# A change to a kernel

A Trainium2 kernel in raw Bass. Each change is traced through the code before it is run; then its result is given, and at the end why.

## The inputs

From the reference program:

~~~python
D_MODEL = 1024
BATCH = 1
SEQ = 128
DEPTH = 1
DEC_BATCH = 1
DEC_SEQ = 128
PAST_LEN = 128
GRID_W = 64
HEAD_DIM = 64
ATT_HEADS = 8
ATT_KV_HEADS = 2
ATT_WIDTH = ATT_HEADS * HEAD_DIM
KV_WIDTH = ATT_KV_HEADS * HEAD_DIM
RW_HEADS = 4
RW_WIDTH = RW_HEADS * HEAD_DIM
RW_DECAY_LORA = 64
RW_AAA_LORA = 64
RW_GATE_LORA = 128
RW_GN_EPS = 64e-5
HG_HEADS = 4
HG_WIDTH = HG_HEADS * HEAD_DIM
HG_CHUNK = 32
HG_F_MIN = 1e-6
MIX_WIDTH = ATT_WIDTH + RW_WIDTH + HG_WIDTH
IN_SIZES = (ATT_WIDTH, KV_WIDTH, KV_WIDTH, RW_WIDTH, RW_WIDTH, RW_WIDTH, 2 * RW_DECAY_LORA, 2 * RW_AAA_LORA, RW_GATE_LORA, HG_WIDTH, 2 * HG_WIDTH, HG_WIDTH, HG_WIDTH)
IN_WIDTH = ATT_WIDTH + 2 * KV_WIDTH + 3 * RW_WIDTH + 2 * RW_DECAY_LORA + 2 * RW_AAA_LORA + RW_GATE_LORA + 5 * HG_WIDTH
N_EXPERTS = 32
TOP_K = 4
EXPERT_FF = D_MODEL
SWIGLU_LIMIT = 7.0
SWIGLU_ALPHA = 1.702
MOE_BLOCK = 128
Q_BLOCK = 128
ROPE_THETA = 10000.0
NORM_EPS = 1e-6
~~~

The reference program's inputs, by name, type and shape:

~~~text
x_prompt: float32 [1, 128, 1024]
x_sample: float32 [1, 128, 1024]
cache_att_k: float32 [1, 1, 2, 128, 64]
cache_att_v: float32 [1, 1, 2, 128, 64]
state_rwkv: float32 [1, 1, 2, 4, 64, 64]
state_hgrn: float32 [1, 1, 2, 4, 64, 64]
c: float32 [1, 1024]
c_ctx: float32 [1024]
w_mod: float32 [1, 1024, 6144]
b_mod: float32 [1, 6144]
norm_mix_g: float32 [1, 1024]
norm_ffn_g: float32 [1, 1024]
w_in: float32 [1, 1024, 3200]
w_out: float32 [1, 1024, 1024]
att_qnorm_g: float32 [1, 64]
att_knorm_g: float32 [1, 64]
rw_w0: float32 [1, 2, 256]
rw_w2: float32 [1, 2, 64, 256]
rw_a0: float32 [1, 2, 256]
rw_a2: float32 [1, 2, 64, 256]
rw_g2: float32 [1, 128, 256]
rw_kk: float32 [1, 256]
rw_ka: float32 [1, 256]
rw_rk: float32 [1, 4, 64]
rw_gn_g: float32 [1, 256]
rw_gn_b: float32 [1, 256]
hg_lb: float32 [1, 2, 256]
hg_norm_g: float32 [1, 64]
router_w: float32 [1, 1024, 32]
router_b: float32 [1, 32]
moe_w_gu: float32 [1, 32, 1024, 2048]
moe_b_gu: float32 [1, 32, 2048]
moe_w_down: float32 [1, 32, 1024, 1024]
moe_b_down: float32 [1, 32, 1024]
final_norm_g: float32 [1024]
~~~

## The kernel

This version passes the check below. Parts that the changes do not touch are left out, as marked.

~~~python
from contextlib import ExitStack
import math
import numpy as np
import concourse.bass as bass
from concourse import mybir
F32 = mybir.dt.float32
I32 = mybir.dt.int32
U32 = mybir.dt.uint32
ALU = mybir.AluOpType
ACT = mybir.ActivationFunctionType
AX = mybir.AxisListType
P = 128
D = 1024
KC = D // P
DH = 64
FF = 1024
NE = 32
TOPK = 4
CAP = 64
NBATCH = 2 * P // CAP
EPS = 1e-6
# ... lines 22 to 24 left out
AQ, AK, AV, RR, RK, RV, RWD, RAD, RGD, HQ, HF, HI, HG, IN_W = (
# ... lines 26 to 29 left out
ROT = 6
# ... lines 31 to 36 left out
for kind, k, slot in FRONT:
# ... lines 38 to 56 left out
def constants():
# ... lines 58 to 66 left out
    for d in range(2):
        before = (r < t) if d == 0 else (r > t)
# ... lines 69 to 101 left out
def psum_jobs():
    jobs = [("cT",), ("modT",)]
    jobs += [("xT", s, h) for s in range(2) for h in range(2)]
    def halves(s):
        return [("rw_cum", s, 0), ("rw_cum", s, 1), ("rw_half", s)] + ([("rw_s0T", s)] if s else [])
# ... lines 107 to 114 left out
    def hg_exp(s, u):
        return [("hg_E", s, u, 0), ("hg_E", s, u, 1)]
# ... lines 117 to 124 stand in the diff
    jobs += [("rw_W", 0, 2)] + halves(1) + hg_rows(0)
    jobs += [("rw_W", 0, 3)] + hg_exp(0, 0) + hg_exp(0, 1)
# ... lines 127 to 133 left out
    jobs += [("rw_W", 1, 4)] + hg_exp(1, 1) + [("at_PT", 1, i) for i in range(4)]
    jobs += [("rw_W", 1, 5)] + hg_att(1, 0) + hg_exp(1, 2) + hg_att(1, 1) + [("mixT", 0, 0), ("mixT", 0, 1)] + hg_exp(1, 3)
# ... lines 136 to 143 stand in the diff
    with ExitStack() as ctx:
        def sb(name, shape, dt=F32):
            return ctx.enter_context(nc.sbuf_tensor(name, shape, dt))
        sems = {}
        def sem(name):
            if name not in sems:
                sems[name] = ctx.enter_context(nc.semaphore(name))
            return sems[name]
        ring = sb("ring", [P, NSLOT, SLOT])
        const = sb("const_sb", [P, CONST_W])
        param = sb("param_sb", [P, PARAM_W])
        proj = sb("proj", [P, 2, IN_W])
        hT_t = sb("hT", [P, 2 * D])
        h_t = sb("h_nat", [P, 2 * D])
        mix = sb("mix", [P, 2, D])
        x = sb("x_res", [P, 2, D])
        mod_sb = sb("mod_sb", [P, 3, 512])
        small = sb("small", [P, 256])
        router_w = sb("router_w_sb", [P, KC, NE])
# ... lines 163 to 168 stand in the diff
        def C(name):
            lo, hi = CONST[name]
            return const[:, lo:hi]
        def Pm(name):
            lo, hi = PARAM[name]
            return param[:, lo:hi]
        ident, ones, eye = C("ident"), C("ones"), C("eye")
# ... lines 176 to 178 left out
        def carve(base, items):
            offs, w = layout(items)
            assert w <= base.shape[1], (w, base.shape)
            return {n: base[:, lo:hi] for n, (lo, hi) in offs.items()}
# ... lines 183 to 189 left out
        early = carve(keep["TL"], [("c", P), ("csig", P), ("g_col", KC), ("sq", D), ("modT", 512), ("s1", 2 * KC)])
# ... lines 191 to 194 left out
        TL = [keep["TL"].rearrange("p (d x n) -> p d x n", d=2, x=4), param[:, 0:2 * D].rearrange("p (d x n) -> p d x n", d=2, x=4)]
# ... lines 196 to 204 left out
        X, Y, W = (at[n].rearrange("p (d n t) -> p d n t", d=2, n=4) for n in ("X", "Y", "W"))
# ... lines 206 to 218 left out
        flat = proj[:, :, :].rearrange("p s n -> p (s n)")
        gate1 = param[:, 0:2 * D].rearrange("p (s n) -> p s n", s=2)
        scale2, shift2, gate2 = proj[:, :, RR:RR + D], h, mix
# ... lines 222 to 232 stand in the diff
                                          ("as", 20), ("mx", 4), ("sum", 8)])
        idx8 = sel_e["idx8"].bitcast(U32).rearrange("p (s k) -> p s k", s=2)
        count_i = sel_e["cnt_i"].bitcast(I32)
# ... lines 236 to 248 stand in the diff
        PER = dict(rw_E=2, rw_TL=4, rw_eye=2, rw_X0=1, rw_Y0=1, rw_Xsum=5, rw_Ysum=6, rw_Wsb=5, rw_Xsb=4, rw_Ysb=5, rw_R1=1,
                   rw_u1=1, rw_Rsb=4, rw_usb=4, rw_o_sb=2, hg_sig=1, hg_f=1, hg_pre=1, hg_logf=1, hg_E_sb=4, hg_qL=4, hg_attD=4,
                   at_qk=1, at_P=2, at_shift=2)
        def open_bank(pe, *name):
            k = jobs[name]
            if k >= ROT:
                pe.wait_ge(free[k % ROT], k // ROT)
            return bank[k % ROT]
        def filled(ins, *name):
            ins.then_inc(full[jobs[name] % ROT], 1)
        def take(eng, *name):
            k = jobs[name]
            eng.wait_ge(full[k % ROT], k // ROT + 1)
            return bank[k % ROT]
        def done(ins, *name):
            ins.then_inc(free[jobs[name] % ROT], 1)
        def after(eng, *name):
            eng.wait_ge(free[jobs[name] % ROT], jobs[name] // ROT + 1)
        class Steps:
            def __init__(self, eng, name):
                self.eng, self.sem, self.n = eng, sem(name), 0
            def __call__(self, ins):
# ... lines 271 to 286 stand in the diff
        w_out = a["w_out"][0].rearrange("(c p) n -> p c n", p=P)
        @block.sync
        def _(sp):
            def ring_load(slot, src):
                n = src.shape[1] * src.shape[2]
                sp.dma_start(ring[:, slot, 0:n].rearrange("p (c n) -> p c n", c=src.shape[1]), src).then_inc(ring_full[slot], 16)
            def expert_rows(e, j):
                w, part = (a["moe_w_gu"], j // 2) if j < 4 else (a["moe_w_down"], j - 4)
                if isinstance(e, int):
                    rows = w[0, e].rearrange("(h p c) n -> h p (c n)", h=2, c=4)[part]
# ... lines 297 to 299 left out
            def expert_load(e, j, slot):
                sp.dma_start(ring[:, slot, :], expert_rows(e, j)).then_inc(ring_full[slot], 16)
            def second_load(j, kc):
                sp.dma_start(second[j][kc], expert_rows(1, j)[:, 2048 * kc:2048 * kc + 2048]).then_inc(sem(f"second_in{j}{kc}"), 16)
            def spread(dst, lo, s, name):
                sp.dma_start(dst, rows_dram[s, lo:lo + D].unsqueeze(0).to_broadcast([P, D])).then_inc(sem(name), 16)
            for kind, k, slot in FRONT:
                if kind == "mod0":
                    ring_load(slot, w_mod[:, 2 * k:2 * k + 2, 0:2048])
                if kind == "in":
                    if k < 2:
                        sp.wait_ge(sem("mod_used"), 1 + k)
                    else:
                        name = ("proj", k - 2, 1)
                        sp.wait_ge(full[jobs[name] % ROT], jobs[name] // ROT + 1)
                    lo, w = PIECES[k]
                    ring_load(slot, w_in[:, :, lo:lo + w])
                if kind == "mod":
                    sp.wait_ge(sem("mod_used"), 3 + k)
                    g, j = 1 + k // 4, k % 4
                    ring_load(slot, w_mod[:, 2 * j:2 * j + 2, 2048 * g:2048 * (g + 1)])
            for g in (1, 2):
                sp.wait_ge(sem("mod_sb"), g + 1)
# ... lines 323 to 325 left out
            sp.wait_ge(sem("rows_out"), 64)
            sp.wait_ge(sem("state_out"), 16)
            ring_load(3, w_out[:, 4:8, :])
            sp.wait_ge(sem("at_done"), 1)
            sp.wait_ge(sem("cache_out"), 32)
            ring_load(4, w_out[:, 0:4, :])
            sp.wait_ge(free[jobs["rw_T", 1, 1, 1] % ROT], jobs["rw_T", 1, 1, 1] // ROT + 1)
            for s in range(2):
                spread(gate1[:, s, :], 2 * D, s, "gate1_in")
            sp.wait_ge(sem("hg_done"), 1)
            sp.wait_ge(sem("hg_out"), 16)
            expert_load(0, 0, 0)
            expert_load(0, 1, 1)
            sp.wait_ge(full[jobs["rw_y", 1] % ROT], jobs["rw_y", 1] // ROT + 1)
            for s, name in enumerate(("x_prompt", "x_sample")):
                sp.dma_start(x[:, s, :], a[name][0]).then_inc(sem("x_again"), 16)
            for s in range(2):
                spread(shift2[:, s, :], 3 * D, s, "mod2_in")
            sp.wait_ge(sem("mixed"), 2)
            for s in range(2):
                spread(scale2[:, s, :], 4 * D, s, "mod2_in")
            sp.dma_start(ffn_g, a["norm_ffn_g"][0].unsqueeze(0).to_broadcast([P, D])).then_inc(sem("mod2_in"), 16)
# ... lines 348 to 351 left out
            sp.wait_ge(full[jobs["out", 1, 1] % ROT], jobs["out", 1, 1] // ROT + 1)
            expert_load(0, 3, 3)
# ... lines 354 to 362 stand in the diff
                expert_load(1, j, SECOND[j])
            with sp.Fori(2, NE) as e:
                for j, slot in enumerate(LATER):
                    sp.wait_ge(ring_used[slot], loads(slot, e) - 1)
                    expert_load(e, j, slot)
            sp.wait_ge(sem("counted"), 1)
            need = sp.value_load(count_i[0:1, 0:1])
            with sp.If(need > CAP):
                with sp.Fori(1, NBATCH) as b:
                    with sp.Fori(0, NE) as e:
                        for j, slot in enumerate(LATER):
                            sp.wait_ge(ring_used[slot], loads(slot, b * NE + e) - 1)
                            expert_load(e, j, slot)
            sp.wait_ge(sem("y_ready"), 1)
            sp.dma_start(a["y_prompt"][0], h[:, 0, :]).then_inc(sem("y_out"), 16)
            sp.wait_ge(sem("y_ready"), 2)
            sp.dma_start(a["y_sample"][0][:, 0:512], h[:, 1, 0:512]).then_inc(sem("y_out"), 16)
            sp.wait_ge(sem("y_last"), 1)
            sp.dma_start(a["y_sample"][0][:, 512:D], h[:, 1, 512:D]).then_inc(sem("y_out"), 16)
            sp.wait_ge(sem("y_out"), 48)
        @block.gpsimd
        def _(pool):
            pool.wait_ge(sem("zeroed"), 1)
            bsrc = a["b_mod"][0].rearrange("(g q n) -> q g n", g=3, q=4)
            for s in range(2):
                pool.dma_start(mod_sb[s:s + 97:32], bsrc).then_inc(sem("bmod_in"), 16)
            slot, times = FRONT_AT["in", 1]
            pool.wait_ge(ring_full[slot], 16 * times)
            pool.dma_start(Pm("kk"), a["rw_kk"][0].unsqueeze(0).to_broadcast([P, 256])).then_inc(sem("kk_in"), 16)
            slot, times = FRONT_AT["in", 2]
            pool.wait_ge(ring_full[slot], 16 * times)
            for name, src in (
# ... lines 395 to 400 left out
                pool.dma_start(Pm(name), src.unsqueeze(0).to_broadcast([P, n])).then_inc(sem("param_in"), 16)
# ... lines 402 to 415 left out
            pool.dma_start(router_w[:, :, :], a["router_w"][0].rearrange("(c p) e -> p c e", p=P)).then_inc(sem("mixer_in"), 16)
            def unit_start(s):
                for name in ("X", "Y"):
                    pool.tensor_copy(at[name].rearrange("p (a t) -> p a t", a=8), bc(eye, [P, 8, DH], 1)).then_inc(sem("rw_eye"), 1)
            pool.wait_ge(sem("const_in"), 16)
# ... lines 421 to 426 stand in the diff
            pool.dma_start(a["new_att_v"][0, 0].rearrange("g t d -> t g d"),
                           proj[:, 0, AV:AV + P].rearrange("t (g d) -> t g d", g=2)).then_inc(sem("cache_out"), 16)
            after(pool, "rw_u", 0)
# ... lines 430 to 433 left out
            after(pool, "hg_st", 0)
# ... lines 435 to 437 left out
                bg = a["moe_b_gu"][0, bass.ds(e, 1)] if not isinstance(e, int) else a["moe_b_gu"][0, e:e + 1]
                pool.dma_start(bias_q, bg.rearrange("o (q n) -> (o q) n", q=4)).then_inc(sem("bias_gu"), 16)
# ... lines 440 to 446 stand in the diff
                biases(e)
            pool.wait_ge(sem("counted"), 1)
            need = pool.value_load(count_i[0:1, 0:1])
            with pool.If(need > CAP):
# ... lines 451 to 455 left out
        def _(pe):
# ... lines 457 to 470 left out
            def transposes(name, sources):
                b = open_bank(pe, *name)
                at_col = 0
                for src in sources:
                    rows, cols = src.shape[0], 1
                    for n in src.shape[1:]:
                        cols *= n
                    last = pe.transpose(b[0:cols, at_col:at_col + rows], src, ident[0:rows, 0:rows])
                    at_col += rows
                filled(last, *name)
# ... lines 481 to 493 left out
            def rw_gates(s):
                after(pe, "rw_loraT", s)
# ... lines 496 to 498 left out
                b = [open_bank(pe, "rw_wa", s, d) for d in range(2)]
                for x_, wt in enumerate(("w2", "a2")):
                    for d in range(2):
                        mm = pe.matmul(b[d][:, 256 * x_:256 * x_ + 256], LORA[s][part64(d), x_, :], keep[wt][part64(d), :],
                                       start=True, stop=True)
                        if x_:
# ... lines 505 to 510 stand in the diff
                    b = open_bank(pe, "rw_cum", s, d)
                    pe.matmul(b[:, 0:256], C(f"cent{d}"), SA[s][:, d, 0, :], start=True, stop=True)
                    filled(pe.matmul(b[:, 256:512], C(f"excl{d}"), SA[s][:, d, 0, :], start=True, stop=True), "rw_cum", s, d)
                b = open_bank(pe, "rw_half", s)
                for d in range(2):
                    for p in range(2):
                        k = 2 * (2 * d + p)
                        mm = pe.matmul(b[:, k:k + 2], SA[s][:, d, 0, P * p:P * p + P], C(f"halves{d}"), start=True, stop=True)
                filled(mm, "rw_half", s)
# ... lines 520 to 566 left out
                        pe.wait_ge(sem("mod_sb"), 2 + k)
# ... lines 568 to 842 left out
            pe.wait_ge(sem("mod_sb"), 1)
# ... lines 844 to 858 left out
            rw_lora(0)
# ... lines 860 to 870 stand in the diff
            project(5, 0)
# ... lines 872 to 957 left out
            project_out(1)
# ... lines 959 to 989 stand in the diff
                for s in range(2):
                    for half in range(2):
                        mm = pe.matmul(b_misc[CAP * half:CAP * half + CAP, :], moe["hot"][:, CAP * s:CAP * s + CAP],
                                       h[:, s, 512 * half:512 * half + 512], start=(s == 0), stop=(s == 1),
                                       skip_group_check=True)
                mm.then_inc(sem("xe_full"), 1)
            def turn(out, src):
                cols = src.rearrange("p (k c) -> p c k", c=4)
                for c in range(4):
                    mm = pe.transpose(out[:, P * c:P * c + P], cols[:, c, :], ident)
                return mm
# ... lines 1001 to 1015 left out
            def expert(n, place, more=0):
# ... lines 1017 to 1048 left out
                if not isinstance(n, int) or n:
                    pe.wait_ge(sem("scat_sb"), n + 1)
# ... lines 1051 to 1053 left out
                else:
                    pe.wait_ge(sem("y_sb"), n + 1 + more)
                    scatter()
                pe.wait_ge(sem("act_ready"), n + 1)
                turn(b_down, moe["act"]).then_inc(sem("actT_full"), 1)
                pe.wait_ge(sem("xe_sb"), n + 2)
                turn(b_misc, moe["xe"]).then_inc(sem("xeT_full"), 1)
                pe.wait_ge(sem("actT_sb"), n + 1)
                for j in range(2):
                    weights(4 + j)
                    for kc in range(4):
                        k = 4 * j + kc
                        for half in range(2):
                            mm = pe.matmul(b_down[CAP * half:CAP * half + CAP, :], aT[:, k % 4, k // 4, :],
                                           ring[:, place[4 + j], D * kc + 512 * half:D * kc + 512 * half + 512],
                                           start=(k == 0), stop=(k == KC - 1), skip_group_check=True)
                    read(4 + j, mm)
                    if j == 0:
                        pe.wait_ge(sem("xeT_sb"), n + 2)
                        pe.wait_ge(sem("hotg_ready"), n + 1)
                        for s in range(2):
# ... lines 1075 to 1086 stand in the diff
                expert(e, LATER)
            pe.wait_ge(sem("y_sb"), NE + 1)
            pe.wait_ge(sem("scat_sb"), NE + 1)
            scatter()
            need = pe.value_load(count_i[0:1, 0:1])
            with pe.If(need > CAP):
# ... lines 1093 to 1095 left out
                pe.wait_ge(sem("y_sb"), NBATCH * NE + 2)
                pe.wait_ge(sem("scat_sb"), NBATCH * NE + 1)
                scatter()
        @block.scalar
        def _(act):
            A = act.activation
            powers = [0]
            def inverse_root(t):
                powers[0] += 1
                act.wait_ge(sem("pow_in"), powers[0])
                A(t, t, ACT.Sqrt).then_inc(sem("pow_out"), 1)
# ... lines 1107 to 1169 left out
            def rw_new_state():
                b = take(act, "rw_st", 0)
                for k in range(4):
                    A(state_a[:, DH * k:DH * k + DH], b[:, DH * k:DH * k + DH], ACT.Copy,
                      scale=sel_e["d"][:, 2 * k + 1:2 * k + 2]).then_inc(sem("rw_st_sb"), 1)
# ... lines 1175 to 1236 left out
            for k, src in enumerate((a["c_ctx"], a["c"][0], a["norm_mix_g"][0])):
                act.dma_start(early["c"][KC * k:KC * k + KC, :], src.rearrange("(c p) -> c p", p=P)).then_inc(sem("c_in"), 16)
# ... lines 1239 to 1242 left out
            A(early["csig"][0:2 * KC, :], early["c"][0:2 * KC, :], ACT.Sigmoid).then_inc(sem("c_sig"), 1)
            act.wait_ge(sem("x_in"), 32)
            for s in range(2):
                if s:
                    act.wait_ge(sem("x_sq"), 1)
                A(early["sq"], x[:, s, :], ACT.Square, accum_out=sel_e["a"][:, s:s + 1]).then_inc(sem("x_sq"), 1)
# ... lines 1249 to 1254 left out
            for part in range(2):
# ... lines 1256 to 1260 left out
                act.wait_ge(sem("hT_prompt"), 4 * part + 4)
                done(act.nop(), "xT", 0, part)
            project(0)
            project(1)
            inverse_root(tiny["kr"])
# ... lines 1266 to 1268 left out
            rw_gate_in(0)
            project(3)
# ... lines 1271 to 1276 stand in the diff
            act.wait_ge(sem("lb_shift"), 1)
            A(lb_w, lb_w, ACT.Exp).then_inc(sem("lb_exp"), 1)
# ... lines 1279 to 1281 left out
            inverse_root(tiny["as"][:, 0:10])
# ... lines 1283 to 1342 left out
            rw_second_rows(1)
            hg_scores(1, 3)
# ... lines 1345 to 1361 stand in the diff
            def turned(n):
                act.wait_ge(sem("xeT_full"), n)
                A(moe["xeT"], bank[7][:, :], ACT.Copy).then_inc(sem("xeT_sb"), 1)
            def expert(n, more=0):
                act.wait_ge(sem("glu_sb"), n + 1)
                A(moe["sig"], moe["glu"], ACT.Sigmoid, scale=ALPHA).then_inc(sem("sig_sb"), 1)
# ... lines 1368 to 1371 left out
                A(moe["scat"], bank[7][:, 0:2 * P], ACT.Copy).then_inc(sem("scat_sb"), 1)
# ... lines 1373 to 1383 left out
            for s in range(2):
# ... lines 1385 to 1387 left out
                A(hT_t[:, 0:D], x[:, s, :], ACT.Square, accum_out=sel_e["c"][:, s:s + 1]).then_inc(sem("x3_sq"), 1)
# ... lines 1389 to 1391 left out
            A(h[:, 1, 0:512], x[:, 1, 0:512], ACT.Copy, scale=sel_e["c"][:, 3:4]).then_inc(sem("y_ready"), 1)
        @block.vector
        def _(dve):
            tt, ts, stt = dve.tensor_tensor, dve.tensor_scalar, dve.scalar_tensor_tensor
# ... lines 1396 to 1408 left out
            def rstd(out, ss, scale, eps):
                k = rstd_in(out, ss, scale, eps)
                dve.wait_ge(sem("pow_out"), k)
# ... lines 1412 to 1414 left out
                done(dve.tensor_copy(proj[:, 1, lo:lo + w], b[:, 0:w]), "proj", n, 1)
            def add_mod(g):
                dve.wait_ge(sem("mod_used"), 4 * g + 4)
                tt(mod_sb[:, g, :], bank[7 if g != 1 else 6][:, :], mod_sb[:, g, :], ALU.add).then_inc(sem("mod_sb"), 1)
# ... lines 1419 to 1508 left out
                dve.tensor_copy(at["X"], bank[6][:, :]).then_inc(sem("rw_Xsb"), 1)
# ... lines 1510 to 1591 left out
            def at_heads(s, k):
# ... lines 1593 to 1603 left out
                else:
                    pairs = [P, 10, 32]
                    x1, x2 = (qn.rearrange("p (h i e) -> p h i e", h=10, e=2)[:, :, :, e] for e in range(2))
# ... lines 1607 to 1642 left out
            dve.tensor_copy(keep["c_silu"].rearrange("p (c m) -> p m c", m=32)[:, 0:2, :],
                            b[:, 0:2 * KC].rearrange("p (m c) -> p m c", m=2)).then_inc(sem("c_silu"), 1)
# ... lines 1645 to 1648 left out
            for s in range(2):
                ts(h[:, s, :], x[:, s, :], sel_e["a"][:, 2 + s:3 + s], None, ALU.mult).then_inc(sem("x_norm"), 1)
# ... lines 1651 to 1656 left out
            for s in range(2):
                stt(out=s1[:, s, :].rearrange("p (q c) -> p q c", q=2), in0=mT[:, 2:4, :, s], scalar=1.0, in1=g_col,
                    op0=ALU.add, op1=ALU.mult).then_inc(sem("s1_ready"), 1)
            dve.wait_ge(sem("s1_ready"), 2)
            for part in range(2):
                b = take(dve, "xT", 1, part)
                for c in range(4):
                    ts(hT[:, 1, 4 * part + c, :], b[:, P * c:P * c + P], s1[:, 1, 4 * part + c:4 * part + c + 1],
                       mT[:, part, c, 1:2], ALU.mult, ALU.add).then_inc(sem("hT_sample"), 1)
                dve.wait_ge(sem("hT_sample"), 4 * part + 4)
# ... lines 1667 to 1675 left out
            project(3)
# ... lines 1677 to 1682 stand in the diff
            add_mod(2)
# ... lines 1684 to 1736 left out
            dve.nop().then_inc(sem("mixed"), 1)
# ... lines 1738 to 1747 left out
            dve.nop().then_inc(sem("at_done"), 1)
# ... lines 1749 to 1753 left out
            dve.nop().then_inc(sem("hg_done"), 1)
# ... lines 1755 to 1757 left out
            dve.nop().then_inc(sem("mixed"), 1)
            dve.wait_ge(sem("mod2_in"), 16 * 5)
            sc = scale2
            for s in range(2):
# ... lines 1762 to 1824 stand in the diff
                for s in range(2):
                    ins = ts(moe["hot"][:, CAP * s:CAP * s + CAP], cut(C("iota"), b * P, CAP), cut(pos[:, s, :], e, 1), None,
                             ALU.is_equal)
                ins.then_inc(sem("hot_ready"), 1)
            def one_hot_gated(e, b):
                for s in range(2):
# ... lines 1831 to 1836 stand in the diff
                one_hot_gated(e, b)
                dve.wait_ge(ring_used[place[3]], loads(place[3], n))
                ts(moe["glu"], bank[4][:, :], LIMIT, None, ALU.min).then_inc(sem("glu_sb"), 1)
                ts(moe["lin"], bank[5][:, :], LIMIT, -LIMIT, ALU.min, ALU.max).then_inc(sem("lin_read"), 1)
                dve.wait_ge(sem("lin_read"), n + 1)
                stt(out=moe["lin"], in0=moe["lin"], scalar=1.0, in1=moe["glu"], op0=ALU.add, op1=ALU.mult) \
# ... lines 1843 to 1845 left out
                tt(moe["act"], moe["lin"], moe["sig"], ALU.mult).then_inc(sem("act_ready"), 1)
                dve.wait_ge(sem("actT_full"), n + 1)
                dve.tensor_copy(moe["actT"], bank[6][:, :]).then_inc(sem("actT_sb"), 1)
# ... lines 1849 to 1855 stand in the diff
            with dve.Fori(1, NE - 1) as e:
                expert(e, e, 0, e + 1, 0)
            expert(NE - 1, NE - 1, 0, 0, 1)
            need = dve.value_load(count_i[0:1, 0:1])
            with dve.If(need > CAP):
                dve.wait_ge(sem("scattered"), NE + 1)
                dve.memset(moe["y"], 0.0).then_inc(sem("y_sb"), 1)
# ... lines 1863 to 1870 left out
            for s in range(2):
# ... lines 1872 to 1875 left out
                dve.nop().then_inc(sem("x3"), 1)
# ... lines 1877 to 1909 left out
~~~

## The check

Each version is built for the chip and then run in the instruction-level simulator with its race detector on. The run must end, and the outputs must be finite and agree with the reference within bounds. A version can fail by a data race, a semaphore race, a deadlock, NaN or inf, wrong values, a read of memory that it has not written, or a refusal by the build. The simulator fills memory that was never written with NaN and refuses most reads of bytes that still belong to an earlier tile.

## Change 1, to the kernel above

~~~diff
--- before.py
+++ after.py
@@ -117,8 +117,8 @@
     def hg_att(s, u):
         return [("hg_off", s, u), ("hg_att", s, u)]
     jobs += [("proj", 0, 0), ("proj", 0, 1), ("proj", 1, 0), ("proj", 1, 1), ("proj", 2, 0), ("proj", 2, 1)]
-    jobs += [("proj", 3, 0), ("rw_loraT", 0), ("proj", 3, 1), ("rw_loraT", 1), ("rw_wa", 0, 0), ("rw_wa", 0, 1), ("rw_g", 0)]
-    jobs += [("proj", 4, 0), ("rw_wa", 1, 0), ("rw_wa", 1, 1), ("rw_g", 1), ("proj", 4, 1)] + halves(0)
+    jobs += [("proj", 3, 0), ("rw_loraT", 0), ("proj", 3, 1), ("rw_loraT", 1), ("shT",), ("rw_wa", 0, 0), ("rw_wa", 0, 1), ("rw_g", 0)]
+    jobs += [("proj", 4, 0), ("rw_wa", 1, 0), ("rw_wa", 1, 1), ("rw_g", 1), ("shW",), ("proj", 4, 1)] + halves(0)
     jobs += [("proj", 5, 0)] + turned(0) + [("proj", 5, 1)] + heads(0) + pairs(0)
     jobs += [("proj", 6, 0), ("at_S", 0, 0), ("at_S", 0, 1)]
     jobs += [("rw_W", 0, 1), ("proj", 6, 1), ("at_PT", 0, 0), ("at_PT", 0, 1), ("at_o", 0)]
@@ -136,8 +136,7 @@
     jobs += [("at_o", 1)]
     jobs += [("rw_R", 1), ("rw_u", 1)] + hg_att(1, 2) + [("rw_y", 1)] + hg_att(1, 3) + [("hg_o", 1)]
     jobs += [("out", 0, 0), ("out", 0, 1), ("mixT", 1, 0), ("mixT", 1, 1), ("out", 1, 0), ("out", 1, 1)]
-    jobs += [("h2T", s, h) for s in range(2) for h in range(2)]
-    jobs += [("router",), ("pos",)]
+    jobs += [("h2T", 0, 0), ("h2T", 0, 1), ("h2T", 1, 0), ("router", 0), ("h2T", 1, 1), ("router", 1), ("pos",)]
     return {name: k for k, name in enumerate(jobs)}
 def build(nc, a):
     jobs = psum_jobs()
@@ -163,6 +162,8 @@
         omlb = sb("hg_rest", [P, 512])
         sg_sample = sb("hg_sig_sample", [P, 512])
         bank = [ctx.enter_context(nc.psum_tensor(f"bank{i}", [P, 512], F32)) for i in range(8)]
+        router_c = sb("router_c", [P, 3 * NE])
+        bias_dram = nc.dram_tensor("router_rows", (2, NE), F32, kind="Internal").ap()
         rows_dram = nc.dram_tensor("mod_rows", (2, 6 * D), F32, kind="Internal").ap()
         hT = hT_t[:, :].rearrange("p (s c t) -> p s c t", s=2, c=KC)
         h = h_t[:, :].rearrange("p (s n) -> p s n", s=2)
@@ -222,11 +223,12 @@
         ffn_g = proj[:, 0, RR + D:RR + 2 * D]
         moe_used = 8 * 512 + 2 * CAP + 4 * P
         moe = carve(flat, [("xe", 512), ("xeT", 512), ("glu", 512), ("sig", 512), ("lin", 512), ("act", 512),
-                           ("actT", 512), ("y", 512), ("hot", 2 * CAP), ("hotg", 2 * P), ("scat", 2 * P)])
+                           ("actT", 512), ("y", 512)])
+        moe.update(carve(mod_sb[:, :, :].rearrange("p g n -> p (g n)"), [("hot", 2 * CAP), ("hotg", 2 * P), ("scat", 2 * P), ("gateT", 2 * P)]))
         fin_g = flat[:, moe_used + 2 * P:moe_used + 2 * P + D]
         b_down_sb = param[0:NE, 2 * D:3 * D]
         bias_q = param[0:97:32, 3 * D:3 * D + 512]
-        gate_t = flat[0:NE, moe_used:moe_used + 2 * P]
+        gate_t = moe["gateT"][0:NE]
         sel_e = carve(small[:, :], [("pos", 2 * NE), ("gate", 2 * NE), ("m8", 16), ("e4", 8), ("a", 16), ("b", 16), ("c", 16),
                                     ("idxf", 8), ("d", 16), ("cnt", 1), ("cnt_i", 1), ("idx8", 16)])
         tiny = carve(small[:, 0:4 * NE], [("kk", 8), ("kr", 8), ("bonus", 8), ("gn", 8), ("gr", 8), ("hn", 8), ("hr", 8),
@@ -236,13 +238,14 @@
         one8 = omlb[:, 0:2 * TOPK * NE].rearrange("p (s k e) -> p s k e", s=2, k=TOPK)
         tmp_e = omlb[:, 2 * TOPK * NE:4 * TOPK * NE].rearrange("p (s k e) -> p s k e", s=2, k=TOPK)
         selm = sg_sample[:, 0:2 * NE].rearrange("p (s e) -> p s e", s=2)
+        router_row = router_c[0:2, 2 * NE:3 * NE]
+        router_add = router_c[:, 0:2 * NE].rearrange("p (s e) -> p s e", s=2)
         pos = sel_e["pos"].rearrange("p (s e) -> p s e", s=2)
         gate = sel_e["gate"].rearrange("p (s e) -> p s e", s=2)
         full = [sem(f"bank_full{i}") for i in range(ROT)]
         free = [sem(f"bank_free{i}") for i in range(ROT)]
         ring_full = [sem(f"ring_full{i}") for i in range(NSLOT)]
         ring_used = [sem(f"ring_used{i}") for i in range(NSLOT)]
-        phase = sem("phase")
         second = [[const[:, MIXER:MIXER + 2048], const[:, MIXER + 2048:MIXER + SLOT]], [param[:, 0:2 * D], hT_t[:, :]]]
         def loads(slot, n):
             return n + 1 if slot < 4 else n if not isinstance(n, int) or n else 1
@@ -271,16 +274,12 @@
                 ins.then_inc(self.sem, 1)
                 self.n += 1
                 self.eng.wait_ge(self.sem, self.n)
-        def end_phase(eng, k):
-            eng.drain().then_inc(phase, 1)
-            eng.wait_ge(phase, 3 * (k + 1))
         def bc(ap, shape, *axes):
             for ax in axes:
                 ap = ap.unsqueeze(ax)
             return ap.to_broadcast(shape)
         def part64(b):
             return slice(DH * b, DH * b + DH)
-        PH_ROUTE = 0
         block = ctx.enter_context(nc.Block())
         w_mod = a["w_mod"][0].rearrange("(c p) n -> p c n", p=P)
         w_in = a["w_in"][0].rearrange("(c p) n -> p c n", p=P)
@@ -354,9 +353,9 @@
             expert_load(0, 4, 4)
             for s in range(2):
                 spread(gate2[:, s, :], 5 * D, s, "gate2_in")
-            sp.wait_ge(sem("x2_sq"), 2)
+            sp.wait_ge(sem("x2_sq"), 4)
             second_load(1, 0)
-            sp.wait_ge(full[jobs["router",] % ROT], jobs["router",] // ROT + 1)
+            sp.wait_ge(full[jobs["router", 1] % ROT], jobs["router", 1] // ROT + 1)
             second_load(1, 1)
             for j in range(2, NSLOT):
                 sp.wait_ge(ring_used[SECOND[j]], 1)
@@ -421,6 +420,10 @@
             pool.wait_ge(sem("mod_used"), 12)
             unit_start(0)
             pool.memset(at["AKd"], 0.0).then_inc(sem("ak_zero"), 1)
+            pool.wait_ge(sem("router_row"), 1)
+            pool.dma_start(bias_dram, router_row).then_inc(sem("router_row_out"), 16)
+            pool.wait_ge(sem("router_row_out"), 16)
+            pool.dma_start(router_add, bias_dram.unsqueeze(0).to_broadcast([P, 2, NE])).then_inc(sem("router_add_in"), 16)
             pool.wait_ge(sem("at_keys"), 1)
             pool.dma_start(a["new_att_k"][0, 0].rearrange("g t d -> t g d"),
                            at["qn"][:, 512:640].rearrange("t (g d) -> t g d", g=2)).then_inc(sem("cache_out"), 16)
@@ -440,7 +443,12 @@
             pool.wait_ge(sem("mixed"), 2)
             pool.dma_start(b_down_sb, a["moe_b_down"][0]).then_inc(sem("b_down_in"), 16)
             biases(0)
-            pool.wait_ge(sem("x2_sq"), 2)
+            pool.wait_ge(sem("mod2_in"), 16 * 5)
+            pool.wait_ge(sem("u2"), 4)
+            pool.wait_ge(sem("rstd2"), 2)
+            pool.tensor_scalar(scale2[:, 1, :], scale2[:, 1, :], sel_e["b"][:, 5:6], None, ALU.mult).then_inc(sem("h2_scaled"), 1)
+            pool.wait_ge(sem("h2_scaled"), 1)
+            pool.tensor_tensor(h[:, 1, :], scale2[:, 1, :], h[:, 1, :], ALU.add).then_inc(sem("h2"), 1)
             pool.dma_start(fin_g, a["final_norm_g"].unsqueeze(0).to_broadcast([P, D])).then_inc(sem("fin_in"), 16)
             with pool.Fori(1, NE) as e:
                 pool.wait_ge(sem("bias_used"), e)
@@ -505,6 +513,13 @@
                             filled(mm, "rw_wa", s, d)
                 b = open_bank(pe, "rw_g", s)
                 filled(pe.matmul(b[:, 0:256], LORA[s][:, 2, :], keep["g2"], start=True, stop=True), "rw_g", s)
+            def router_rows():
+                after(pe, "shT")
+                b = open_bank(pe, "shW")
+                shT = early["modT"].rearrange("p (c q m) -> p c q m", c=4, q=4)
+                for c in range(KC):
+                    mm = pe.matmul(b[0:2, 0:NE], shT[:, c % 4, 2 + c // 4, 0:2], router_w[:, c, :], start=(c == 0), stop=(c == KC - 1))
+                filled(mm, "shW")
             def rw_sums(s):
                 for d in range(2):
                     pe.wait_ge(sem("rw_sa"), 2 * s + d + 1)
@@ -860,11 +875,14 @@
             modulation("mod", 3)
             project(3, 1)
             rw_lora(1)
+            pe.wait_ge(sem("mod_sb"), 2)
+            transposes(("shT",), [mod_sb[:, 1, P * c:P * (c + 1)] for c in range(4)])
             rw_gates(0)
             modulation("mod", 4)
             project(4, 0)
             modulation("mod", 5)
             rw_gates(1)
+            router_rows()
             project(4, 1)
             modulation("mod", 6)
             rw_sums(0)
@@ -959,31 +977,34 @@
             def keep_busy(n):
                 for _ in range(n):
                     pe.matmul(bank[7][:, :], ident, C("iota")[:, 0:512], start=True, stop=True)
-            for s in range(2):
-                if s:
-                    keep_busy(9)
-                pe.wait_ge(sem("h2"), s + 1)
-                for part in range(2):
-                    transposes(("h2T", s, part), [h[:, s, P * c:P * c + P] for c in range(4 * part, 4 * part + 4)])
-            b = open_bank(pe, "router")
-            for s in range(2):
-                for part in range(2):
-                    after(pe, "h2T", s, part)
+            def turn_u(s, part):
+                pe.wait_ge(sem("u2"), 2 * s + part + 1)
+                transposes(("h2T", s, part), [scale2[:, s, P * c:P * c + P] for c in range(4 * part, 4 * part + 4)])
+            def router(s):
+                b = open_bank(pe, "router", s)
                 for c in range(KC):
-                    mm = pe.matmul(b[:, NE * s:NE * s + NE], hT[:, s, c, :], router_w[:, c, :],
-                                   start=(c == 0), stop=(c == KC - 1))
-            filled(mm, "router")
-            keep_busy(2)
+                    if c % 4 == 0:
+                        after(pe, "h2T", s, c // 4)
+                    mm = pe.matmul(b[:, 0:NE], hT[:, s, c, :], router_w[:, c, :], start=(c == 0), stop=(c == KC - 1))
+                filled(mm, "router", s)
+            turn_u(0, 0)
+            turn_u(0, 1)
+            turn_u(1, 0)
+            router(0)
+            keep_busy(1)
+            turn_u(1, 1)
+            router(1)
+            keep_busy(1)
             pe.wait_ge(sem("chosen"), 1)
             b = open_bank(pe, "pos")
             before = C("earlier")
             pe.matmul(b[:, 0:NE], before, selm[:, 0, :], start=True, stop=True)
-            pe.matmul(b[:, NE:2 * NE], ones, selm[:, 0, :], start=True, stop=False)
-            pe.matmul(b[:, NE:2 * NE], before, selm[:, 1, :], start=False, stop=True)
-            pe.matmul(b[:, 2 * NE:3 * NE], ones, selm[:, 0, :], start=True, stop=False)
-            filled(pe.matmul(b[:, 2 * NE:3 * NE], ones, selm[:, 1, :], start=False, stop=True), "pos")
-            keep_busy(2)
-            end_phase(pe, PH_ROUTE)
+            pe.matmul(b[:, NE:2 * NE], ones, selm[:, 0, :], start=True, stop=False, skip_group_check=True)
+            pe.matmul(b[:, 2 * NE:3 * NE], ones, selm[:, 0, :], start=False, stop=False, skip_group_check=True)
+            pe.wait_ge(sem("chosen"), 2)
+            pe.matmul(b[:, NE:2 * NE], before, selm[:, 1, :], start=False, stop=True, skip_group_check=True)
+            filled(pe.matmul(b[:, 2 * NE:3 * NE], ones, selm[:, 1, :], start=False, stop=True, skip_group_check=True), "pos")
+            keep_busy(1)
             acc = bank[0:4]
             b_glu, b_lin, b_down, b_misc = bank[4:8]
             def gather():
@@ -1075,12 +1096,16 @@
                             mm = pe.transpose(b_misc[:, P * s:P * s + P], moe["hotg"][:, P * s:P * s + P], ident)
                         mm.then_inc(sem("scat_full"), 1)
             pe.wait_ge(sem("hot_ready"), 1)
+            pe.wait_ge(sem("h2"), 2)
             gather()
+            pe.wait_ge(sem("xe_sb"), 1)
+            turn(b_misc, moe["xe"]).then_inc(sem("xeT_full"), 1)
+            pe.wait_ge(sem("gate_ready"), 1)
             for s in range(2):
                 mm = pe.transpose(b_down[0:NE, P * s:P * s + P], gate[:, s, :], ident)
             mm.then_inc(sem("gateT_full"), 1)
-            pe.wait_ge(sem("xe_sb"), 1)
-            turn(b_misc, moe["xe"]).then_inc(sem("xeT_full"), 1)
+            for name in (("h2T", 0, 0), ("h2T", 0, 1), ("h2T", 1, 0), ("router", 0), ("h2T", 1, 1), ("router", 1), ("pos",)):
+                after(pe, *name)
             expert(0, FIRST)
             expert(1, SECOND)
             with pe.Fori(2, NE) as e:
@@ -1271,6 +1296,8 @@
             rw_gate_in(1)
             rw_lora(0)
             rw_lora(1)
+            b = take(act, "shT")
+            done(A(early["modT"], b[:, :], ACT.Copy), "shT")
             rw_gates(0)
             project(4)
             rw_gates(1)
@@ -1345,17 +1372,28 @@
             inverse_root(tiny["gr"][:, 4:8])
             inverse_root(tiny["hr"][:, 4:8])
             turn_mix(1)
-            for s in range(2):
-                act.wait_ge(sem("x2"), s + 1)
-                A(gate1[:, s, :], x[:, s, :], ACT.Square, accum_out=sel_e["b"][:, s:s + 1]).then_inc(sem("x2_sq"), 1)
-                inverse_root(sel_e["b"][:, 2 + s:3 + s])
-            for s in range(2):
-                for part in range(2):
-                    b = take(act, "h2T", s, part)
-                    done(A(hT[:, s, 4 * part:4 * part + 4, :], b[:, :].rearrange("p (c t) -> p c t", c=4), ACT.Copy), "h2T", s, part)
-            act.wait_ge(sem("shifted"), 1)
+            def squares(s, part):
+                o = slice(512 * part, 512 * part + 512)
+                act.wait_ge(sem("x2"), 2 * s + part + 1)
+                A(gate1[:, s, o], x[:, s, o], ACT.Square, accum_out=sel_e["b"][:, 2 * s + part:2 * s + part + 1]).then_inc(sem("x2_sq"), 1)
+            def root(s):
+                act.wait_ge(sem("var2"), s + 1)
+                A(sel_e["b"][:, 4 + s:5 + s], sel_e["b"][:, 4 + s:5 + s], ACT.Sqrt, scale=float(D)).then_inc(sem("rstd2"), 1)
+            def turned_u(s, part):
+                b = take(act, "h2T", s, part)
+                done(A(hT[:, s, 4 * part:4 * part + 4, :], b[:, :].rearrange("p (c t) -> p c t", c=4), ACT.Copy), "h2T", s, part)
+            squares(0, 0)
+            squares(0, 1)
+            root(0)
+            squares(1, 0)
+            turned_u(0, 0)
+            turned_u(0, 1)
+            squares(1, 1)
+            turned_u(1, 0)
+            root(1)
+            turned_u(1, 1)
+            act.wait_ge(sem("shifted"), 2)
             A(sel_e["e4"], sel_e["e4"], ACT.Exp).then_inc(sem("exp4"), 1)
-            end_phase(act, PH_ROUTE)
             def gathered(n):
                 act.wait_ge(sem("xe_full"), n)
                 A(moe["xe"], bank[7][:, :], ACT.Copy).then_inc(sem("xe_sb"), 1)
@@ -1677,6 +1715,10 @@
             rw_bias(0)
             rw_bias(1)
             bounds()
+            b = take(dve, "shW")
+            tt(router_row, b[0:2, 0:NE], Pm("router_b")[0:2], ALU.add).then_inc(sem("router_row"), 1)
+            dve.wait_ge(sem("router_row"), 1)
+            done(dve.nop(), "shW")
             project(4)
             rw_gates(0)
             rw_rows(0)
@@ -1762,63 +1804,6 @@
                 step(stt(out=sc[:, s, :], in0=sc[:, s, :], scalar=1.0, in1=ffn_g, op0=ALU.add, op1=ALU.mult))
             dve.wait_ge(sem("gate1_in"), 32)
             dve.wait_ge(sem("x_again"), 32)
-            for s in range(2):
-                for part in range(2):
-                    o = slice(512 * part, 512 * part + 512)
-                    b = take(dve, "out", s, part)
-                    step(tt(gate1[:, s, o], gate1[:, s, o], b[:, :], ALU.mult))
-                    done(dve.nop(), "out", s, part)
-                tt(x[:, s, :], x[:, s, :], gate1[:, s, :], ALU.add).then_inc(sem("x2"), 1)
-                dve.wait_ge(sem("x2_sq"), s + 1)
-                rstd(sel_e["b"][:, 2 + s:3 + s], sel_e["b"][:, s:s + 1], 1.0 / D, EPS)
-                step(stt(out=sc[:, s, :], in0=x[:, s, :], scalar=sel_e["b"][:, 2 + s:3 + s], in1=sc[:, s, :],
-                         op0=ALU.mult, op1=ALU.mult))
-                tt(h[:, s, :], sc[:, s, :], h[:, s, :], ALU.add).then_inc(sem("h2"), 1)
-            b = take(dve, "router")
-            dve.wait_ge(sem("h2"), 2)
-            lg = sel_e["pos"].rearrange("p (s e) -> p s e", s=2)
-            step(tt(lg, b[:, 0:2 * NE].rearrange("p (s e) -> p s e", s=2), bc(Pm("router_b"), [P, 2, NE], 1), ALU.add))
-            done(dve.nop(), "router")
-            m8 = sel_e["m8"].rearrange("p (s k) -> p s k", s=2)
-            for s in range(2):
-                dve.max(m8[:, s, :], lg[:, s, :]).then_inc(sem("max8"), 1)
-            dve.wait_ge(sem("max8"), 2)
-            for s in range(2):
-                dve.max_index(idx8[:, s, :], m8[:, s, :], lg[:, s, :]).then_inc(sem("index8"), 1)
-            dve.wait_ge(sem("index8"), 2)
-            e4 = sel_e["e4"].rearrange("p (s k) -> p s k", s=2)
-            step(tt(e4, m8[:, :, 0:4], m8[:, :, 0:1].to_broadcast([P, 2, 4]), ALU.subtract))
-            dve.nop().then_inc(sem("shifted"), 1)
-            idxf = sel_e["idxf"].rearrange("p (s k) -> p s k", s=2)
-            step(dve.tensor_copy(idxf, idx8[:, :, 0:4]))
-            after(dve, "router")
-            full4 = [P, 2, TOPK, NE]
-            for s in range(2):
-                tt(one8[:, s], bc(C("iota_e"), [P, TOPK, NE], 1), bc(idxf[:, s], [P, TOPK, NE], 2), ALU.is_equal) \
-                    .then_inc(sem("one_hot"), 1)
-            dve.wait_ge(sem("one_hot"), 2)
-            for s in range(2):
-                dve.tensor_reduce(selm[:, s, :], one8[:, s].rearrange("p k e -> p e k"), AX.X, ALU.add)
-            dve.drain().then_inc(sem("chosen"), 1)
-            dve.wait_ge(sem("exp4"), 1)
-            ssum = sel_e["a"][:, 4:6]
-            step(dve.tensor_reduce(ssum, e4, AX.X, ALU.add))
-            step(dve.reciprocal(ssum, ssum))
-            step(tt(e4, e4, bc(ssum, [P, 2, TOPK], 2), ALU.mult))
-            for s in range(2):
-                step(tt(tmp_e[:, s], one8[:, s], bc(e4[:, s], [P, TOPK, NE], 2), ALU.mult))
-            for s in range(2):
-                step(dve.tensor_reduce(gate[:, s, :], tmp_e[:, s].rearrange("p k e -> p e k"), AX.X, ALU.add))
-            b = take(dve, "pos")
-            step(stt(out=pos, in0=selm, scalar=-1e4, in1=b[:, 0:2 * NE].rearrange("p (s e) -> p s e", s=2),
-                     op0=ALU.mult, op1=ALU.add))
-            step(ts(pos, pos, 1e4, None, ALU.add))
-            step(dve.tensor_reduce(sel_e["cnt"], b[:, 2 * NE:3 * NE], AX.X, ALU.max))
-            step(dve.tensor_copy(count_i[:, :], sel_e["cnt"]))
-            dve.nop().then_inc(sem("counted"), 1)
-            end_phase(dve, PH_ROUTE)
-            dve.nop().then_inc(sem("y_sb"), 1)
-            dve.nop().then_inc(sem("scat_sb"), 1)
             def cut(ap, at_, n):
                 return ap[:, at_:at_ + n] if isinstance(at_, int) else ap[:, bass.ds(at_, n)]
             def one_hot(e, b):
@@ -1831,6 +1816,67 @@
                     ins = ts(moe["hotg"][:, P * s:P * s + P], cut(C("iota"), b * P, P), cut(pos[:, s, :], e, 1),
                              cut(gate[:, s, :], e, 1), ALU.is_equal, ALU.mult)
                 ins.then_inc(sem("hotg_ready"), 1)
+            lg = sel_e["pos"].rearrange("p (s e) -> p s e", s=2)
+            m8 = sel_e["m8"].rearrange("p (s k) -> p s k", s=2)
+            e4 = sel_e["e4"].rearrange("p (s k) -> p s k", s=2)
+            idxf = sel_e["idxf"].rearrange("p (s k) -> p s k", s=2)
+            ss, var = sel_e["b"][:, 0:4], sel_e["b"][:, 4:6]
+            def residual(s, part):
+                o, k = slice(512 * part, 512 * part + 512), 2 * s + part + 1
+                b = take(dve, "out", s, part)
+                step(tt(gate1[:, s, o], gate1[:, s, o], b[:, :], ALU.mult))
+                done(dve.nop(), "out", s, part)
+                tt(x[:, s, o], x[:, s, o], gate1[:, s, o], ALU.add).then_inc(sem("x2"), 1)
+                dve.wait_ge(sem("x2"), k)
+                tt(sc[:, s, o], x[:, s, o], sc[:, s, o], ALU.mult).then_inc(sem("u2"), 1)
+            def variance(s):
+                dve.wait_ge(sem("x2_sq"), 2 * s + 2)
+                step(ts(var[:, s:s + 1], ss[:, 2 * s:2 * s + 1], ss[:, 2 * s + 1:2 * s + 2], D * EPS, ALU.add, ALU.add))
+                dve.reciprocal(var[:, s:s + 1], var[:, s:s + 1]).then_inc(sem("var2"), 1)
+            def choose(s):
+                b = take(dve, "router", s)
+                dve.wait_ge(sem("rstd2"), s + 1)
+                step(stt(out=lg[:, s, :], in0=b[:, 0:NE], scalar=var[:, s:s + 1], in1=router_add[:, s, :], op0=ALU.mult, op1=ALU.add))
+                done(dve.nop(), "router", s)
+                step(dve.max(m8[:, s, :], lg[:, s, :]))
+                step(dve.max_index(idx8[:, s, :], m8[:, s, :], lg[:, s, :]))
+                step(dve.tensor_copy(idxf[:, s, :], idx8[:, s, 0:4]))
+                step(tt(one8[:, s], bc(C("iota_e"), [P, TOPK, NE], 1), bc(idxf[:, s], [P, TOPK, NE], 2), ALU.is_equal))
+                step(dve.tensor_reduce(selm[:, s, :], one8[:, s].rearrange("p k e -> p e k"), AX.X, ALU.add))
+                dve.nop().then_inc(sem("chosen"), 1)
+                tt(e4[:, s, :], m8[:, s, 0:4], m8[:, s, 0:1].to_broadcast([P, 4]), ALU.subtract).then_inc(sem("shifted"), 1)
+            residual(0, 0)
+            residual(0, 1)
+            variance(0)
+            residual(1, 0)
+            dve.wait_ge(sem("rstd2"), 1)
+            stt(out=h[:, 0, :], in0=sc[:, 0, :], scalar=var[:, 0:1], in1=h[:, 0, :], op0=ALU.mult, op1=ALU.add).then_inc(sem("h2"), 1)
+            residual(1, 1)
+            variance(1)
+            dve.wait_ge(sem("router_add_in"), 16)
+            choose(0)
+            choose(1)
+            b = take(dve, "pos")
+            step(stt(out=pos, in0=selm, scalar=-1e4, in1=b[:, 0:2 * NE].rearrange("p (s e) -> p s e", s=2),
+                     op0=ALU.mult, op1=ALU.add))
+            step(ts(pos, pos, 1e4, None, ALU.add))
+            one_hot(0, 0)
+            step(dve.tensor_reduce(sel_e["cnt"], b[:, 2 * NE:3 * NE], AX.X, ALU.max))
+            done(dve.nop(), "pos")
+            step(dve.tensor_copy(count_i[:, :], sel_e["cnt"]))
+            dve.nop().then_inc(sem("counted"), 1)
+            dve.wait_ge(sem("exp4"), 1)
+            ssum = sel_e["a"][:, 4:6]
+            step(dve.tensor_reduce(ssum, e4, AX.X, ALU.add))
+            step(dve.reciprocal(ssum, ssum))
+            step(tt(e4, e4, bc(ssum, [P, 2, TOPK], 2), ALU.mult))
+            for s in range(2):
+                step(tt(tmp_e[:, s], one8[:, s], bc(e4[:, s], [P, TOPK, NE], 2), ALU.mult))
+            for s in range(2):
+                step(dve.tensor_reduce(gate[:, s, :], tmp_e[:, s].rearrange("p k e -> p e k"), AX.X, ALU.add))
+            dve.nop().then_inc(sem("gate_ready"), 1)
+            dve.nop().then_inc(sem("y_sb"), 1)
+            dve.nop().then_inc(sem("scat_sb"), 1)
             def expert(n, e, b, e_next, b_next, more=0, place=LATER):
                 dve.wait_ge(sem("xe_full"), n + 1)
                 one_hot(e_next, b_next)
@@ -1849,7 +1895,6 @@
                 dve.wait_ge(ring_used[place[5]], loads(place[5], n))
                 dve.wait_ge(sem("scattered"), n + 1 + more)
                 dve.tensor_copy(moe["y"], bank[6][:, :]).then_inc(sem("y_sb"), 1)
-            one_hot(0, 0)
             dve.wait_ge(sem("gateT_full"), 1)
             dve.tensor_copy(gate_t, bank[6][0:NE, 0:2 * P]).then_inc(sem("gateT_sb"), 1)
             expert(0, 0, 0, 1, 0, place=FIRST)
~~~

### Trace

1. The hunks, in order.
- Jobs: ("shT",) is added after rw_loraT 1, ("shW",) after rw_g 1. The tail becomes h2T00, h2T01, h2T10, router0, h2T11, router1, pos.
- New tile `router_c` [128, 96] and DRAM `router_rows`.
- hot, hotg, scat and gateT move from `flat` to `mod_sb`.
- `phase` and `end_phase` go, a three-engine barrier.
- sync: x2_sq threshold 4, router 1.
- gpsimd: writes and broadcasts the router row; scales scale2[:,1,:] and adds it into h[:,1,:].
- PE: router_rows, the shT transposes, turn_u and router per half, pos without some starts, gate transposes later, `after` on seven jobs.
- ACT: shT copy, half-row squares, root.
- DVE: shW row; residual, variance and choose replace the old route code; one_hot(0, 0) is earlier.

2. PE order against job order. PE runs rw_lora(1), shT, rw_gates(0), project(4,0), rw_gates(1), router_rows, project(4,1), which matches the list. With shT = k: rw_wa00 = k+1, rw_wa01 = k+2, rw_g0 = k+3, proj40 = k+4, rw_g1 = k+7, shW = k+8, proj41 = k+9. With ROT = 6, shW needs rw_wa01 freed. DVE takes shW before `project(4)`. In the old list proj41 needed rw_wa01's bank as well, and DVE took proj41 before its rw_gates(0), so that release cannot sit in DVE's rw_gates(0). Now proj41 needs rw_g0 freed. Whether ACT or DVE frees rw_g lies in left-out lines, so this stays open.

3. Is the shift row indexed correctly? Group 1 of mod_sb covers columns 2D to 4D at partition 32q+m, so q = 2, 3 hold shift2. After transposition, column 128c+32q+m holds mod_sb[32q+m, 1, 128c+p]. For kc = 5 the code reads c = 1, q = 3: element 512+128+p = 640+p, equal to 5*128+p. The row is correct, and router_b is added before the broadcast. The waits for router_w (mixer_in) and for router_b are in lines left out.

4. modT shares bytes with keep["TL"]. ACT writes it after `take(act, "shT")`, which follows PE's projection of the sample; that projection waited for the hT_sample writes that read mT. PE reads it in router_rows, and DVE passes shW before project(4) and rw_rows(0). No printed TL writer comes earlier.

5. Space in mod_sb: 128+256+256+256 = 896 of 1536 words. Its old readers are the rows_out DMA (sync waits for 64 before the spreads, and DVE waits for gate1_in) and PE's shT (DVE waited for shW). Both precede one_hot(0, 0).

6. pos without start on columns 64 to 95: the start on columns 32 to 63 clears the written bits of the whole bank, so by the Trainium skill's PSUM page the first no-start write to 64 to 95 overwrites. The later two no-start matmuls add. selm[:,1] is guarded by `pe.wait_ge(sem("chosen"), 2)`. Sums are correct.

7. Tail banks: h2T00 = m, router0 = m+3, h2T11 = m+4, router1 = m+5, pos = m+6. h2T00 needs out00, h2T11 needs out10, router1 needs out11, pos needs h2T00. DVE frees each out bank in `residual`, ACT frees h2T. DVE's variance(1) needs x2_sq 4; squares(1,1) sits behind turned_u(0,1), which needs only u2 2. root(1) sits behind turned_u(1,0), which needs u2 3. No cycle appears. Before the experts PE waits on seven consecutive jobs, which cover banks 0 to 5.

8. The statistic: var = ss0 + ss1 + D*EPS, reciprocal, then Sqrt with scale D gives 1/sqrt(mean + EPS). var2 and rstd2 order the two engines. ACT's squares overwrite a gate1 half only after x2 shows that DVE's add has read it; second_load(1, 0) waits for all four squares.

9. With the barrier gone, who protects scale2, which PE now reads as u? `turn_u` does `pe.wait_ge(sem("u2"), 2 * s + part + 1)` and transposes `scale2[:, s, P * c:P * c + P]`. For s = 0 DVE writes h[:,0,:] and leaves scale2 alone. For s = 1 gpsimd does `pool.tensor_scalar(scale2[:, 1, :], scale2[:, 1, :], sel_e["b"][:, 5:6], None, ALU.mult)`, in place over all 1024 columns. Must PE's reads of scale2[:,1,:] be complete by then?

10. gpsimd's waits before that write: mod2_in 80, u2 4, rstd2 2. u2 4 only says that DVE wrote the last half. rstd2 2 comes from ACT's root(1). ACT's order is turned_u(0,0), turned_u(0,1), squares(1,1), turned_u(1,0), root(1), turned_u(1,1). So rstd2 2 follows the full count of h2T10, and PE's reads of columns 0 to 511 are ordered.

11. For columns 512 to 1023, turn_u(1,1) is PE's reader. PE issues it after turn_u(1,0), router(0) and keep_busy(1). Its completion shows in the full count of h2T11, which ACT takes after root(1), not before. var2 2 derives from x2_sq 4, from squares(1,1), from x2 4: none of these involves PE's h2T11. The waits in gpsimd's printed preceding lines (`mixed`, 2) are earlier still. Hence at u2 = 4 and rstd2 = 2 gpsimd may write scale2[:,1,512:1024] while PE has yet to read those bytes. Engines are independent processors, as the Trainium skill's architecture overview says, and only semaphores order them.

12. Could values suffer? If gpsimd wins, router 1 sees u already multiplied by the root, and `choose(1)` multiplies again. More likely PE reads first in time, since ACT's square, variance and root still stand between; the accesses remain unordered in any case.

13. Remaining reuse: xeT (512 to 1023) overlaps scale2[:,0] at 768, but PE waits for h2 2 before gather. y (3584 to 4095) overlaps scale2[:,1] at 3968, written only after xe_full. fin_g starts at 4992, where scale2[:,1] ends. h2 is raised by DVE and gpsimd, but the only wait shown is for the total 2.

14. Weighing: the missing order between PE's h2T11 transposes and gpsimd's in-place scale holds on every schedule for an ordering-based detector. The rw_g bank question rests on unseen lines. The forecast is a data race on scale2[:,1,512:1024].

Verdict before the run: it fails with a data race (chance of passing: 13 in 100).

### Result

The version failed with a data race.

~~~text
RaceCondition: Single-core race (core 0)
WRITE(proj) without proper synchronization with prior op READ(proj) which is PE instruction #1530, but this WRITE is only synchronized with PE instructions through #1518.
Prior Instruction I-2239 :  PE Matmult out=[dt.float32@bank5_set+256:[[512, 128], [1, 128]]] in=[dt.float32@const_sb_set:[[5152, 128], [1, 128]], dt.float32@proj_set+4736:[[6400, 128], [1, 128]]] start_tensor_calc=True stop_tensor_calc=True is_transpose=True tile_size=(128, 128) tile_position=(0, 0) 
Current Instruction I-304 :  PL TensorScalarPtr wait:S[rstd2]>=2 out=[dt.float32@proj_set+3968:[[6400, 128], [1, 1024]]] in=[dt.float32@proj_set+3968:[[6400, 128], [1, 1024]], dt.float32@small_set+173:[[256, 128], [1, 1]]] op0=AluOpType.mult reverse0=False op1=AluOpType.bypass reverse1=False apply_transpose=False is_tensor_scalar_addr=False is_scalar_tensor_tensor=False is_tensor_tensor_scan=False negate_second_output=False  update:S[h2_scaled]++1
~~~

## Trying a fix

Step 11 found this fault: PE #1530 reads proj+4736, columns 768 to 895 of scale2[:,1], while I-304's in-place write, waiting on rstd2>=2, is ordered only through PE #1518. Pool must wait for h2T11's full count, the one place that covers all its transposes.

~~~diff
--- before.py
+++ after.py
@@ -447,4 +447,5 @@
             pool.wait_ge(sem("u2"), 4)
             pool.wait_ge(sem("rstd2"), 2)
+            pool.wait_ge(full[jobs["h2T", 1, 1] % ROT], jobs["h2T", 1, 1] // ROT + 1)
             pool.tensor_scalar(scale2[:, 1, :], scale2[:, 1, :], sel_e["b"][:, 5:6], None, ALU.mult).then_inc(sem("h2_scaled"), 1)
             pool.wait_ge(sem("h2_scaled"), 1)
~~~

The last transpose of h2T11 raises the awaited count, so every PE read of scale2[:,1] precedes the write. No later job uses that bank's count. PE reaches h2T11 without h2, which it awaits only before gather, so no cycle arises. Left-out uses of moved tiles and banks could still hide a second fault, but the printed tail orders its other reuses. Chance of passing: 84 in 100.

The patched version passed the check.

The pass confirms that this one added wait closes the race; the patched version was not run on a chip. It cures the fault and keeps every hunk of the change, giving up the overlap of Pool's scale with h2T11's transposes. "the one place" is too strong: ACT's later `done(...)` on h2T11 covers them too, as would `root(1)` placed after `turned_u(1, 1)`.

## Why change 1 failed

The deciding rule, that only semaphores order engines and unsynced access is a real hazard, is in the Trainium skill's architecture overview. Before the change PE never read scale2 here: DVE alone scaled it, and PE transposed `h` after `pe.wait_ge(sem("h2"), s + 1)`.

On a chip (not run), a Pool win would leave columns 512 to 1023 of u scaled twice after `choose(1)`; PE likely reads first.

The trace in hindsight. The forecast before the run was right. Steps 10 and 11 hold and decided it.

Step 2 left the rw_g0 bank open on left-out lines. The patched version keeps that job order and passed, so in the simulator it does not hang. Steps 4 and 5 also leaned on left-out lines, for the sample projection's wait and for the reader behind rows_out; the pass raises no objection to either. Step 5's list of old readers is not complete: DVE's `add_mod` also reads `mod_sb`. Step 9 opens with the barrier gone, but `end_phase` joined only PE, ACT and DVE and came after the routing, so it never ordered gpsimd. Step 12's guess that PE reads first in time was not tested on a chip.

To carry over. When an in-place update of a buffer moves to another engine, or another engine begins to read the buffer, check that its waits follow the last reader's completion for every half of the buffer; here a semaphore raised between two evacuations covered only the first half.
